# A change to a kernel

A Trainium2 kernel in Tile. Each change is traced through the code before it is run; then its result is given, and at the end why.

## The inputs

From the reference program:

~~~python
D_MODEL = 1024
BATCH = 1
SEQ = 512
DEPTH = 1
CHUNK = 64
EPS = 1e-6
ATT_HEADS = 16
ATT_KV_HEADS = 2
HEAD_DIM = 64
ATT_GROUP = ATT_HEADS // ATT_KV_HEADS
ATT_WIDTH = ATT_HEADS * HEAD_DIM
KV_WIDTH = ATT_KV_HEADS * HEAD_DIM
WINDOW = 128
WINDOW_CHUNKS = WINDOW // CHUNK
KEY_BLOCK = (WINDOW_CHUNKS + 1) * CHUNK
ROPE_DIM = HEAD_DIM // 4
ROPE_THETA = 500000.0
SG_BLOCK = 128
SG_GROUPS = 8
SG_WIDTH = 1024
SG_GROUP_WIDTH = SG_WIDTH // SG_GROUPS
N_BRANCHES = 2
IN_SIZES = [ATT_WIDTH, KV_WIDTH, KV_WIDTH, ATT_WIDTH,
            SG_WIDTH, SG_WIDTH, SG_WIDTH,
            N_BRANCHES * D_MODEL]
IN_WIDTH = int(sum(IN_SIZES))
IN_SPLITS = [int(s) for s in np.cumsum(IN_SIZES)[:-1]]
N_META = 16
D_MIX = D_MODEL
D_POOL = D_MIX // 4
POOL_WINDOWS = (2, 4, 8, 16)
POOL_GROUPS = len(POOL_WINDOWS)
POOL_GW = D_POOL // POOL_GROUPS
D_CONV = D_MIX // 4
CONV_K = 31
D_RNN = D_MIX - D_POOL - D_CONV
RG_HEADS = 8
RG_HD = D_RNN // RG_HEADS
RG_CONV_K = 4
RG_C = 8.0
def setup_inputs(seed=0):
    out = dict(first_inputs(seed))
    for name, value in second_inputs(seed + 1).items():
        if name != "x":
            out[name + "_2"] = value
    return out
def setup_inputs(seed=0):
    import zlib
    import numpy as np
    out = dict(_drawn_inputs(seed))
    spreads = {}
    factors = {'b_merge': 23.925,
     'att_sinks': 48.332,
     'sg_ln_g': 8.0,
     'sg_ln_b': 40.453,
     'convb_dw_b_2': 5.869,
     'convb_ln_g_2': 3.67,
     'convb_ln_b_2': 8.0,
     'rg_b_a_2': 62.499,
     'rg_b_x_2': 42.084,
     'sg_b': 3.02}
    for name, (base, spread) in spreads.items():
        noise = np.random.default_rng([zlib.crc32(name.encode()), seed]).standard_normal(out[name].shape)
        drawn = base * np.exp(spread * noise) if base else spread * noise
        out[name] = __import__('jax').numpy.asarray(drawn.astype(out[name].dtype))
    for name, factor in factors.items():
        out[name] = (out[name] * factor).astype(out[name].dtype)
    return out
~~~

## The kernel

This version passes the check below. Parts that the changes do not touch are left out, as marked.

~~~python
from collections import deque
from contextlib import ExitStack
import numpy as np
import concourse.bass as bass
import concourse.tile as tile
from concourse import mybir
from concourse.masks import make_identity
from concourse._compat import with_exitstack
F32 = mybir.dt.float32
F32R = mybir.dt.float32r
AF = mybir.ActivationFunctionType
ALU = mybir.AluOpType
# ... lines 13 to 15 left out
S = 512
D = 1024
NM = 16
T2 = S + NM
NEG = -1e30
C_BM, C_PS, C_DW, C_DB, C_LG, C_LB, C_RW, C_RB, C_BA, C_BX, C_LAM, C_N = (
    0, 16, 18, 80, 82, 84, 86, 102, 106, 110, 114, 118)
class Weights:
    def __init__(self, nc, pool, chunks):
        self.nc, self.pool, self.chunks = nc, pool, chunks
        self.raw_free = deque(["r0", "r1"])
        self.sets = deque([(pool, "w0"), (pool, "w1")])
        self.raw = {}
        self.ready = {}
        self.retired = set()
        self.lows = deque()
        self.n_dma = self.n_split = self.n_get = 0
    def load(self, most=9):
        while self.n_dma < len(self.chunks) and self.raw_free and self.n_dma < most + self.n_get:
            ap, a, b = self.chunks[self.n_dma]
            tag = self.raw_free.popleft()
# ... lines 37 to 40 left out
    def split(self):
        nc = self.nc
        _, a, b = self.chunks[self.n_split]
        raw, rtag = self.raw.pop(self.n_split)
        pool, tag = self.sets.popleft()
        t = pool.tile([128, 2, a, b], F32R, tag=tag, name="wsp")
        h = a // 2
        parts = (slice(0, h), slice(h, a))
        for s in parts:
            nc.scalar.activation(out=t[:, 0, s, :], in_=raw[:, s, :], func=AF.Copy)
        def low():
            for s in parts:
                nc.vector.tensor_tensor(out=t[:, 1, s, :], in0=raw[:, s, :],
                                        in1=t[:, 0, s, :].bitcast(F32), op=ALU.subtract)
            self.raw_free.append(rtag)
        self.lows.append(low)
        self.ready[self.n_split] = (t, (pool, tag))
        self.n_split += 1
    def flush(self):
        while self.lows:
            self.lows.popleft()()
# ... lines 62 to 66 left out
    def get(self):
        while self.n_split <= self.n_get:
            self.flush()
            self.load()
            self.split()
        self.flush()
        i = self.n_get
        self.n_get += 1
        t, key = self.ready.pop(i)
        return t, key
    def release(self, key):
        if key[1] not in self.retired:
            self.sets.append(key)
    def lend(self, tag):
        self.retired.discard(tag)
        self.sets.append((self.pool, tag))
    def retire(self, tag):
        self.retired.add(tag)
        self.sets = deque(k for k in self.sets if k[1] != tag)
@with_exitstack
def two_blocks_kernel(ctx: ExitStack, tc: tile.TileContext, d, out):
    nc = tc.nc
    ctx.enter_context(tc.manual_schedule())
    cp = ctx.enter_context(tc.tile_pool(name="cp", bufs=1))
    sp = ctx.enter_context(tc.tile_pool(name="sp", bufs=1))
    gbp = ctx.enter_context(tc.tile_pool(name="gbp", bufs=2))
    pp = ctx.enter_context(tc.tile_pool(name="pp", bufs=2))
    tfp = ctx.enter_context(tc.tile_pool(name="tfp", bufs=2))
    trp = ctx.enter_context(tc.tile_pool(name="trp", bufs=1))
    sm = ctx.enter_context(tc.tile_pool(name="sm", bufs=4))
    pm = ctx.enter_context(tc.tile_pool(name="pm", bufs=4, space=PSUM))
    pt = ctx.enter_context(tc.tile_pool(name="pt", bufs=2, space=PSUM))
    def slot(i, shape, dt, name):
        return sp.tile(shape, dt, tag=f"S{i}", name=name)
    def bank(shape=(128, 512)):
        return pm.tile(list(shape), F32, tag="mm", name="mm")
# ... lines 103 to 112 stand in the diff
    def ca(w, c, r=0):
        return (w[r:r + 1024, c:c + 256].rearrange("(k p) n -> p k n", p=128), 8, 256)
    def cb(w, c, r=0):
        return [(w[r + 512 * h:r + 512 * h + 512, c:c + 512].rearrange("(k p) n -> p k n", p=128), 4, 512)
                for h in range(2)]
    chunks = [ca(w_in, 1024), ca(w_in, 0), ca(w_in, 2304)]
    chunks += [ca(w_in, 256), ca(w_in, 2560), ca(w_in, 512), ca(w_in, 2816), ca(w_in, 768), ca(w_in, 3072)]
    chunks += cb(w_in, 3328) + cb(w_in, 3840)
    chunks += [ca(w_in, 4352 + 256 * i) for i in range(4)]
    chunks += [ca(w_in, 1280 + 256 * i) for i in range(4)]
    chunks += [ca(w_in, 5376 + 256 * i) for i in range(8)]
# ... lines 124 to 132 stand in the diff
        return cb(d["w_down_2"], 0, 1024 * q) + cb(d["w_down_2"], 512, 1024 * q)
    chunks += c_up(0) + c_up(1) + c_dn(0) + c_up(2) + c_dn(1) + c_up(3) + c_dn(2) + c_dn(3)
    W = Weights(nc, sp, chunks)
    pending = []
    now = [0]
    auto = [True]
    def later(fn, n=1, prio=1):
        pending.append((now[0] + n, prio, len(pending), fn))
    def tick():
        now[0] += 1
        due = sorted((e for e in pending if e[0] <= now[0]), key=lambda e: (e[0], e[1], e[2]))
        for e in due:
# ... lines 145 to 158 stand in the diff
        load(out=xt[:, t, :], in_=d["x"][t * 128:(t + 1) * 128, :])
    ident = cp.tile([128, 128], F32, name="ident")
    make_identity(nc, ident)
    cols = cp.tile([128, C_N], F32, name="cols")
    cs = gbp.tile([128, 2, 512], F32, tag="gb", name="cs")
    permf = tfp.tile([128, 512], F32, tag="tf", name="permf")
    maskf = pp.tile([128, 1024], F32, tag="p", name="maskf")
    ind = cp.tile([128, 128], F32, name="ind")
    sink = cp.tile([128, 16], F32, name="sink")
    load(out=permf[:, 0:128], in_=d["perm"])
    load(out=cs, in_=d["rope"].rearrange("a p n -> p a n"))
    load(out=maskf[64:66, :], in_=d["maskk"])
    load(out=ind[64:66, :], in_=d["ind"])
    load(out=sink, in_=d["att_sinks"].partition_broadcast(128))
    W.load()
    load(out=cols, in_=d["cols"])
    nsink = cp.tile([128, 16], F32, name="nsink")
    nh = cp.tile([128, 1], F32, name="nh")
    nc.gpsimd.memset(nh, -0.5)
    perm = cp.tile([128, 128], F32R, name="perm")
    def rstd_of(ss, n, scale=1.0 / D):
        ms = sm.tile([128, 1], F32, tag="ms", name="ms")
        nc.gpsimd.tensor_scalar(out=ms[:n], in0=ss, scalar1=scale, scalar2=EPS, op0=ALU.mult, op1=ALU.add)
        rs = sm.tile([128, 1], F32, tag="rs", name="rs")
        nc.gpsimd.tensor_tensor(out=rs[:n], in0=ms[:n], in1=nh[:n], op=ALU.pow)
        return rs
    def rms(x, n, g, dst, junk):
        ss = sm.tile([128, 1], F32, tag="ss", name="ss")
        act(out=junk, in_=x, func=AF.Square, accum_out=ss[:n])
        rs = rstd_of(ss[:n], n)
        stt(out=dst, in0=x, scalar=rs[:n], in1=g[:n], op0=ALU.mult, op1=ALU.mult)
    def tr8(nat, n, hi, lo, c0):
        t2 = bank2([128, 8, 128])
        for k in range(8):
            nc.tensor.transpose(t2[:, k, 0:n], nat[0:n, k * 128:(k + 1) * 128], ident[0:n, 0:n])
        act(out=hi[:, :, c0:c0 + n], in_=t2[:, :, 0:n], func=AF.Copy)
        tt(out=lo[:, :, c0:c0 + n], in0=t2[:, :, 0:n], in1=f32(hi[:, :, c0:c0 + n]), op=ALU.subtract)
    def split2(hi, lo, src, scale=None):
        if scale is None:
            act(out=hi, in_=src, func=AF.Copy)
            tt(out=lo, in0=src, in1=f32(hi), op=ALU.subtract)
        else:
            act(out=hi, in_=src, func=AF.Copy, scale=scale)
            stt(out=lo, in0=src, scalar=scale, in1=f32(hi), op0=ALU.mult, op1=ALU.subtract)
    def mmT(parts, w, m, xh, xl, nk=8, mid=True):
        c = slice(m * 128, m * 128 + 128)
        for k in range(nk):
            for ps, s in parts:
                mm(ps, w[:, 0, k, c], xh[:, k, s], start=(k == 0), stop=False)
                mm(ps, w[:, 0, k, c], xl[:, k, s], start=False, stop=False)
            if mid and k == nk * 3 // 4 - 1:
                tick()
        for k in range(nk):
            for ps, s in parts:
                mm(ps, w[:, 1, k, c], xh[:, k, s], start=False, stop=(k == nk - 1))
    def mmN(ps, w, k0, xh, xl, t, start, stop, nk=4, kk=None):
        c = slice(t * 128, t * 128 + 128)
        ks = list(range(nk)) if kk is None else kk
        for i, k in enumerate(ks):
            mm(ps, xh[:, k0 + k, c], w[:, 0, k, :], start=start and i == 0, stop=False)
            mm(ps, xl[:, k0 + k, c], w[:, 0, k, :], start=False, stop=False)
            mm(ps, xh[:, k0 + k, c], w[:, 1, k, :], start=False, stop=stop and i == len(ks) - 1)
    full = slice(0, 512)
    hT = slot(0, [128, 8, 512], F32R, "hTh"), slot(1, [128, 8, 512], F32R, "hTl")
    def h_norm(t):
        rms(xt[:, t, :], 128, g1, xt[:, t, :], slot(3, [128, 1024], F32, "junk"))
    def h_tr(t):
        tr8(xt[:, t, :], 128, hT[0], hT[1], t * 128)
# ... lines 227 to 235 left out
    ts(out=nsink, in0=sink, scalar1=-1.0, scalar2=None, op0=ALU.mult)
    kt = slot(4, [128, 4096], F32R, "kt")
# ... lines 238 to 240 left out
    vt = slot(7, [128, 4096], F32R, "vt")
# ... lines 242 to 250 left out
    aT = slot(2, [128, 8, 512], F32, "aT")
    uT = slot(3, [128, 8, 512], F32, "uT")
    hs = {}
    hst = [slot(5 + i, [128, 4, 2, 512], F32R, "hs") for i in range(2)]
# ... lines 255 to 257 left out
    def rope(ps, done):
        qh = trp.tile([128, T2], F32R, tag="qh", name="qh")
        ql = trp.tile([128, T2], F32R, tag="ql", name="ql")
        t1 = tfp.tile([128, 512], F32, tag="tf", name="t1")
        act(out=qh[:, full], in_=ps, func=AF.Copy)
        tt(out=t1, in0=ps, in1=cs[:, 0, :], op=ALU.mult)
        tt(out=ql[:, full], in0=ps, in1=f32(qh[:, full]), op=ALU.subtract)
        def rot():
            p2 = bank()
            mm(p2, perm, qh[:, full], start=True, stop=False)
            mm(p2, perm, ql[:, full], start=False, stop=True)
            tt(out=p2, in0=p2, in1=cs[:, 1, :], op=ALU.mult)
            tt(out=t1, in0=t1, in1=p2, op=ALU.add)
            later(lambda: done(t1), 1, 2)
        later(rot, 2, 2)
    def k_done(t1):
        for g in range(2):
            src = t1[g * 64:g * 64 + 64, :]
            act(out=KS[g * 64:g * 64 + 64, g, :], in_=src, func=AF.Copy)
            if g == 0:
                act(out=KS[64:128, 0, :], in_=src, func=AF.Copy)
            act(out=KH[0:64, g, 1:4, 0:128], in_=src[:, 0:384].rearrange("p (m k) -> p m k", m=3), func=AF.Copy)
            act(out=KH[0:64, g, 1:4, 128:256], in_=src[:, 128:512].rearrange("p (m k) -> p m k", m=3), func=AF.Copy)
# ... lines 281 to 286 left out
    def q_done(j):
        Q, jj = divmod(j, 2)
        def f(t1):
            h = hs[Q] = hst[Q % 2]
            for par in range(2):
                s = 2 * jj + par
                src = t1[par * 64:par * 64 + 64, :]
                act(out=h[0:64, s, :, :], in_=src.unsqueeze(1).to_broadcast([64, 2, 512]), func=AF.Copy)
                if par:
                    act(out=h[64:128, s, 1, :], in_=src, func=AF.Copy)
            def low():
                for par in range(2):
                    s = 2 * jj + par
                    r = slice(par * 64, par * 64 + 64)
                    tt(out=h[64:128, s, 1, :], in0=t1[r, :], in1=f32(h[r, s, 1, :]), op=ALU.subtract)
            later(low, 1, 2)
        return f
    def v_tile(ps):
        t1 = tfp.tile([128, 512], F32, tag="tf", name="vT")
        act(out=t1, in_=ps, func=AF.Copy)
        def f():
            p2 = bank([128, 4, 2, 64])
            for m in range(4):
                nc.tensor.transpose(p2[:, m, :, :].rearrange("p g c -> p (g c)"),
                                    t1[:, m * 128:m * 128 + 128], ident)
            split2(VP[:, 0, :, :, 64:128], VP[:, 1, :, :, 64:128], p2)
        later(f, 2)
    def score(Q, m):
        g, h = Q // 2, hs[Q]
        q = slice(m * 128, m * 128 + 128)
        k0 = max(m - 1, 0)
# ... lines 318 to 324 left out
        stt(out=neg, in0=mx, scalar=-0.125, in1=nsink[:, 4 * Q:4 * Q + 4], op0=ALU.mult, op1=ALU.min)
        dsk = sm.tile([128, 4], F32, tag="dsk", name="dsk")
        tt(out=dsk, in0=sink[:, 4 * Q:4 * Q + 4], in1=neg, op=ALU.add)
# ... lines 328 to 338 left out
        tt(out=den, in0=den, in1=es, op=ALU.add)
# ... lines 340 to 344 left out
    def probT(Q, m, p):
        nb = 2 if m else 1
        t2 = bank2([128, 2, 512])
# ... lines 348 to 358 left out
    def pv(Q, m):
        g = Q // 2
        k0 = max(m - 1, 0)
        nb = 2 if m else 1
        ps = bank()[:, 0:256]
# ... lines 364 to 374 left out
    halves = (slice(0, 256), slice(256, 512))
    def projT(w, m, hv=False):
        ps = bank()
# ... lines 378 to 393 left out
        ps = projT(cur["w"][0], j % 2)
# ... lines 395 to 397 left out
    w, key = W.get()
# ... lines 399 to 419 left out
    ts(out=nl, in0=lam, scalar1=-1.0, scalar2=None, op0=ALU.mult)
    tt(out=e_, in0=lam, in1=nl, op=ALU.max)
    ts(out=spl, in0=nl, scalar1=0.0, scalar2=None, op0=ALU.max)
# ... lines 423 to 447 left out
        (w0, k0), (w1, k1) = vp["w"]
        ps = bank()
# ... lines 450 to 459 left out
    fill = Uq[2:4] + Uu[2:4] + Uq[4:6] + Uu[4:6] + Uq[6:8] + Uu[6:8] + Uv
# ... lines 461 to 470 left out
    gA = gbp.tile([128, 1024], F32, tag="gb", name="gA")
    nc.sync.dma_start(out=gA, in_=d["sg_ln_g"].partition_broadcast(128))
    gB = gbp.tile([128, 1024], F32, tag="gb", name="gB")
# ... lines 474 to 477 left out
    def ln(t):
        st = sm.tile([128, 2, 6], F32, tag="st", name="st")
        for h in range(2):
            nc.vector.bn_stats(out=st[:, h, :], in_=vg[:, t, h * 512:h * 512 + 512])
        mv = sm.tile([128, 2], F32, tag="mv", name="mv")
        nc.vector.bn_aggr(out=mv, in_=st)
        rs = rstd_of(mv[:, 1:2], 128, 1.0)
        stt(out=vg[:, t, :], in0=vg[:, t, :], scalar=mv[:, 0:1], in1=gA, op0=ALU.subtract, op1=ALU.mult)
        stt(out=vg[:, t, :], in0=vg[:, t, :], scalar=rs, in1=gB, op0=ALU.mult, op1=ALU.add)
    w0, k0 = W.get()
# ... lines 488 to 498 left out
        later(lambda t=t: ln(t))
# ... lines 500 to 506 left out
    def sg_wT():
        t2 = bank2([128, 8, 128])
        for g in range(8):
            nc.tensor.transpose(t2[:, g, :], swn[:, g, :], ident)
        act(out=swT[0:64, :, :], in_=t2[0:64, :, :], func=AF.Copy)
        act(out=swT[64:128, :, 64:128], in_=t2[64:128, :, 64:128], func=AF.Copy)
        nc.gpsimd.memset(swT[64:128, :, 0:64], 0.0)
    later(sg_wT, 2)
    for m in range(8):
        act(out=uT[:, m, :], in_=uT[:, m, :], func=AF.Gelu)
    for m in range(8):
        if m % 2 == 0:
            w, key = W.get()
        ps = projT(w, m % 2)
        z = tfp.tile([128, 512], F32, tag="tf", name="zs")
        act(out=z, in_=ps, func=AF.Silu)
        tt(out=uT[:, m, :], in0=uT[:, m, :], in1=z, op=ALU.mult)
        if m % 2:
            W.release(key)
        tick()
    def mix(g):
        ps = bank()
        for n in range(4):
            mm(ps[:, n * 128:n * 128 + 128], vg[:, n, g * 128:g * 128 + 128], swT[:, g, :],
               start=True, stop=True)
        t1 = tfp.tile([128, 512], F32, tag="tf", name="mx")
        tt(out=t1.rearrange("p (n i) -> p n i", n=4), in0=ps.rearrange("p (n i) -> p n i", n=4),
           in1=sgb[:, g, :].unsqueeze(1).to_broadcast([128, 4, 128]), op=ALU.add)
        tt(out=uT[:, g, :], in0=uT[:, g, :], in1=t1, op=ALU.mult)
    ah = slot(4, [128, 8, 512], F32R, "ah")
    al = slot(6, [128, 8, 512], F32R, "al")
    for m in range(8):
        if m % 2 == 0:
            w, key = W.get()
        ps = projT(w, m % 2)
        z = tfp.tile([128, 512], F32, tag="tf", name="za")
        act(out=z, in_=ps, func=AF.Silu)
        tt(out=aT[:, m, :], in0=aT[:, m, :], in1=z, op=ALU.mult)
        split2(ah[:, m, :], al[:, m, :], aT[:, m, :])
        if m % 2:
            W.release(key)
        mix(m)
        tick()
    gT = slot(7, [128, 8, 512], F32, "ga"), slot(5, [128, 8, 512], F32, "gs")
    for m in range(16):
        if m % 2 == 0:
            w, key = W.get()
        ps = projT(w, m % 2)
        act(out=gT[m // 8][:, m % 8, :], in_=ps, func=AF.Sigmoid, bias=cols[:, C_BM + m:C_BM + m + 1])
        if m % 2:
            W.release(key)
        tick()
    sh = slot(0, [128, 8, 512], F32R, "sh")
    sl = slot(1, [128, 8, 512], F32R, "sl")
    h = slot(2, [128, 4, 1024], F32, "h")
    nc.sync.dma_start(out=h, in_=d["x"].rearrange("(t p) n -> p t n", p=128))
    for m in range(8):
        if m % 2 == 0:
            w, key = W.get()
        ps = bank()
        mmT([(ps, full)], w, m % 2, ah, al)
        tt(out=gT[0][:, m, :], in0=gT[0][:, m, :], in1=ps, op=ALU.mult)
        split2(sh[:, m, :], sl[:, m, :], uT[:, m, :])
        if m % 2:
            W.release(key)
        tick()
    gA = gbp.tile([128, 1024], F32, tag="gb", name="gF")
    nc.sync.dma_start(out=gA, in_=d["final_g"].partition_broadcast(128))
    gB = gbp.tile([128, 1024], F32, tag="gb", name="gM")
    nc.sync.dma_start(out=gB, in_=d["mix_norm_g_2"].partition_broadcast(128))
    W.lend("S3")
    yh = slot(4, [128, 8, 512], F32R, "yh")
    yl = slot(6, [128, 8, 512], F32R, "yl")
    for m in range(8):
        if m % 2 == 0:
            w, key = W.get()
        ps = bank()
        mmT([(ps, full)], w, m % 2, sh, sl)
        y = tfp.tile([128, 512], F32, tag="tf", name="y")
        tt(out=y, in0=gT[1][:, m, :], in1=ps, op=ALU.mult)
        tt(out=y, in0=gT[0][:, m, :], in1=y, op=ALU.add)
        split2(yh[:, m, :], yl[:, m, :], y)
        if m % 2:
            W.release(key)
        tick()
    rt = slot(5, [128, 4096], F32, "rawsm")
    sw = slot(7, [128, 2, 1792], F32R, "sw")
# ... lines 594 to 596 left out
    for nm, c0, nt in (("rg_w_a_2", 512, 4), ("rg_w_x_2", 1024, 4), ("pool_w_2", 1536, 2)):
        wv = d[nm].rearrange("(t e) c d -> e c t d", e=2)
        dst = rt[:, c0:c0 + nt * 128].rearrange("p (t n) -> p t n", t=nt)
        for e in range(2):
            nc.sync.dma_start(out=dst[e * 64:e * 64 + 64, :, e * 64:e * 64 + 64], in_=wv[e])
    mt = rt[:, 2048:3072]
    nc.sync.dma_start(out=mt[0:NM, :], in_=d["meta_tokens_2"])
    rt2 = rt[:, 3072:4096]
    def two_phase(xh, xl, evict):
        pss = []
        w0, k0 = W.get()
        for t in range(4):
            pss.append(bank())
            mmN(pss[t], w0, 0, xh, xl, t, True, False)
            tick()
        W.release(k0)
        w1, k1 = W.get()
        for t in range(4):
            mmN(pss[t], w1, 4, xh, xl, t, False, True)
            evict(t, 0, pss[t])
            tick()
        W.release(k1)
        w0, k0 = W.get()
        w1, k1 = W.get()
        for t in range(4):
            ps = bank()
            mmN(ps, w0, 0, xh, xl, t, True, False)
            tick()
            mmN(ps, w1, 4, xh, xl, t, False, True)
            evict(t, 1, ps)
            if t == 3:
                W.release(k0)
                W.release(k1)
# ... lines 630 to 637 stand in the diff
    later(meta, 4)
    def ev_o(t, half, ps):
        c = slice(half * 512, half * 512 + 512)
        tt(out=h[:, t, c], in0=h[:, t, c], in1=ps, op=ALU.add)
        if half:
            ht = h[:, t, :]
            s1 = sm.tile([128, 1], F32, tag="ss", name="s1")
            s2 = sm.tile([128, 1], F32, tag="s2", name="s2")
            act(out=rt2, in_=ht, func=AF.Square, accum_out=s1)
            tt(out=ht, in0=ht, in1=gA, op=ALU.mult)
            act(out=rt2, in_=ht, func=AF.Square, accum_out=s2)
            r1_ = rstd_of(s1, 128)
            nc.gpsimd.tensor_scalar(out=s2, in0=s2, scalar1=r1_, scalar2=r1_, op0=ALU.mult, op1=ALU.mult)
            r2_ = rstd_of(s2, 128)
            rr = sm.tile([128, 1], F32, tag="rr", name="rr")
            nc.gpsimd.tensor_tensor(out=rr, in0=r1_, in1=r2_, op=ALU.mult)
            def fin():
                nat = pp.tile([128, 1024], F32, tag="p", name="nat")
# ... lines 656 to 662 stand in the diff
    A = slice(0, NM + 256)
    B = slice(NM + 256, T2)
    R = slice(NM, T2)
    cv = slot(5, [128, 3392], F32, "cv")
    glu = cv[:, 0:1088].rearrange("p (j n) -> p j n", j=2)
# ... lines 668 to 675 stand in the diff
        if k == 0:
# ... lines 677 to 689 stand in the diff
        return t2
    wg = W.get(), W.get()
    for s in (A, B):
        n = s.stop - s.start
        for i in range(4):
            ps = bank()[:, 0:n]
            m = i % 2
            mmT([(ps, s)], wg[i // 2][0], m, u2[0], u2[1], mid=False)
            if i < 2:
# ... lines 699 to 706 stand in the diff
    cxt = slot(4, [128, 3200], F32, "cxt")
    cx = cxt[:, 0:2128].rearrange("p (j n) -> p j n", j=4)
    ppl = cxt[:, 2128:3184].rearrange("p (j n) -> p j n", j=2)
# ... lines 710 to 715 stand in the diff
        t2 = proj2(w, j % 2)
        for i, s in ((0, A), (1, B)):
            n = s.stop - s.start
# ... lines 719 to 773 stand in the diff
        cg.append(c)
        for m in range(2):
# ... lines 776 to 834 stand in the diff
            o = t2[:, hf, :]
            n = slice(hf * 512, hf * 512 + 512)
            for k in range(2):
# ... lines 838 to 931 stand in the diff
        fT[q] = tuple(slot(i, [128, 8, 512], F32R, "f") for i in fslots[q])
        fh, fl = fT[q]
        def fin(m, ps):
            r = tfp.tile([128, 512], F32, tag="tf", name="r")
            act(out=r, in_=ps, func=AF.Relu)
            act(out=fh[:, m, :], in_=r, func=AF.Square)
            tt(out=r, in0=r, in1=r, op=ALU.mult)
            tt(out=fl[:, m, :], in0=r, in1=f32(fh[:, m, :]), op=ALU.subtract)
        m = 0
        if q == 0:
            ws = [W.get(), W.get()]
            pss = [bank() for _ in range(4)]
            for s in halves:
                for i in range(4):
                    mmT([(pss[i][:, s], s)], ws[i // 2][0], i % 2, u3[0], u3[1], mid=False)
                    if s is halves[1]:
                        fin(i, pss[i])
                    tick()
            for _, key in ws:
                W.release(key)
            m = 4
        while m < 8:
            if m % 2 == 0:
                w, key = W.get()
            ps = bank()
            mmT([(ps, full)], w, m % 2, u3[0], u3[1])
            fin(m, ps)
            if m % 2:
                W.release(key)
            tick()
            m += 1
    def down(q):
        fh, fl = fT.pop(q)
        def ev(t, half, ps):
            c = slice(half * 512, half * 512 + 512)
            tt(out=h[:, t, c], in0=h[:, t, c], in1=ps, op=ALU.add)
            if q == 3 and half:
                nat = pp.tile([128, 1024], F32, tag="p", name="nat")
                rms(h[:, t, :], 128, gB, h[:, t, :], nat)
# ... lines 971 to 1017 left out
_WHOLE = ["x", "norm_g", "w_in", "att_sinks", "sg_w", "sg_b", "sg_ln_g", "sg_ln_b", "w_att_out", "w_sg_out",
          "w_o", "w_in_2", "pool_w_2", "convb_pw_w_2", "rg_w_a_2", "rg_w_x_2", "w_out_2", "mix_norm_g_2",
          "mlp_norm_g_2", "w_up_2", "w_down_2"]
_PLAIN = ["final_g", "meta_tokens_2", "final_norm_g_2"]
def kernel(**inputs):
# ... lines 1023 to 1028 left out
    arrays["cols"] = _cols(a)
# ... lines 1030 to 1032 left out
    for n, v in arrays.items():
        v = np.ascontiguousarray(v)
        feed[f"in_{n}_dram"] = v
        d[n] = nc.dram_tensor(f"in_{n}_dram", v.shape, mybir.dt.from_np(v.dtype), kind="ExternalInput").ap()
# ... lines 1037 to 1041 left out
~~~

## The check

Each version is built for the chip and then run in the instruction-level simulator with its race detector on. The run must end, and the outputs must be finite and agree with the reference within bounds. A version can fail by a data race, a semaphore race, a deadlock, NaN or inf, wrong values, a read of memory that it has not written, or a refusal by the build. The simulator fills memory that was never written with NaN and refuses most reads of bytes that still belong to an earlier tile. Tile gives a tile its slot at its first write; tiles of one tag take their slots in the order in which the code first writes them, while other ready work may be reordered; a deadlock over slots is found when the kernel is built.

## Change 1, to the kernel above

~~~diff
--- before.py
+++ after.py
@@ -103,10 +103,25 @@
     def bank2(shape):
         return pt.tile(list(shape), F32, tag="t2", name="t2")
     act = nc.scalar.activation
-    tt = nc.vector.tensor_tensor
-    ts = nc.vector.tensor_scalar
-    stt = nc.vector.scalar_tensor_tensor
-    mm = nc.tensor.matmul
+    est = {"pe": 0.0, "dve": 0.0}
+    fillers = []
+    def vec(f):
+        def g(**k):
+            n = 1
+            for x in k["out"].shape[1:]:
+                n *= x
+            est["dve"] = max(est["dve"], est["pe"]) + 60 + 1.04 * n
+            return f(**k)
+        return g
+    tt = vec(nc.vector.tensor_tensor)
+    ts = vec(nc.vector.tensor_scalar)
+    stt = vec(nc.vector.scalar_tensor_tensor)
+    def mm(out, lhsT, rhs, start, stop):
+        n = 1
+        for x in rhs.shape[1:]:
+            n *= x
+        est["pe"] += n * 0.42 + 1
+        nc.tensor.matmul(out, lhsT, rhs, start=start, stop=stop)
     def f32(ap):
         return ap.bitcast(F32)
     w_in, w_in2 = d["w_in"], d["w_in_2"]
@@ -124,9 +139,9 @@
     chunks += [ca(d["w_att_out"], 256 * i) for i in range(4)]
     chunks += [ca(d["w_sg_out"], 256 * i) for i in range(4)]
     chunks += cb(d["w_o"], 0) + cb(d["w_o"], 512)
-    chunks += [ca(w_in2, c) for c in (512, 256, 1280, 1536, 768, 1024, 0)]
+    chunks += [ca(w_in2, c) for c in (512, 256, 1280, 1536, 0, 768, 1024)]
     chunks += [(d["w_out_2"][r:r + 256, :].rearrange("(k p) n -> p k n", p=128), 2, 1024)
-               for r in (512, 768, 0, 256)]
+               for r in (0, 512, 768, 256)]
     def c_up(q):
         return [ca(d["w_up_2"], 1024 * q + 256 * i) for i in range(4)]
     def c_dn(q):
@@ -145,14 +160,17 @@
             pending.remove(e)
         for e in due:
             e[3]()
+        est["dve"] += 2300 * len(W.lows)
         W.flush()
+        for f in fillers:
+            f()
         if auto[0]:
             W.pump()
     load = nc.sync.dma_start
     xt = slot(2, [128, 4, 1024], F32, "xt")
     for t in range(2):
         load(out=xt[:, t, :], in_=d["x"][t * 128:(t + 1) * 128, :])
-    g1 = gbp.tile([128, 1024], F32, tag="gb", name="g1")
+    g1 = gbp.tile([128, 1056], F32, tag="gb", name="g1")[:, 0:1024]
     load(out=g1, in_=d["norm_g"].partition_broadcast(128))
     W.load(1)
     for t in range(2, 4):
@@ -630,8 +648,8 @@
             tick()
     u2 = slot(0, [128, 8, T2], F32R, "u2h"), slot(1, [128, 8, T2], F32R, "u2l")
     natm = pp.tile([128, 1024], F32, tag="p", name="natm")
+    rms(mt[0:NM, :], NM, gB, natm[0:NM, :], rt2[0:NM, :])
     def meta():
-        rms(mt[0:NM, :], NM, gB, natm[0:NM, :], rt2[0:NM, :])
         tr8(natm, NM, u2[0], u2[1], 0)
         act(out=sw[:, 0, :], in_=rt[:, 0:1792], func=AF.Copy)
         tt(out=sw[:, 1, :], in0=rt[:, 0:1792], in1=f32(sw[:, 0, :]), op=ALU.subtract)
@@ -656,7 +674,7 @@
                 stt(out=nat, in0=ht, scalar=rr, in1=gB, op0=ALU.mult, op1=ALU.mult)
                 ts(out=ht, in0=ht, scalar1=r1_, scalar2=None, op0=ALU.mult)
                 later(lambda: tr8(nat, 128, u2[0], u2[1], NM + t * 128), 2)
-            later(fin)
+            later(fin, 2)
     two_phase(yh, yl, ev_o)
     W.retire("S3")
     W.retire("S3")
@@ -668,8 +686,10 @@
     acc = cv[:, 1088:2112].rearrange("p (j n) -> p j n", j=2)
     sg = cv[:, 2112:3168].rearrange("p (j n) -> p j n", j=2)
     nc.gpsimd.memset(glu[:, :, 0:16], 0.0)
-    taps = deque()
-    def tap(j, hf, k):
+    taps = deque((j, hf, k) for hf in range(2) for j in range(2) for k in range(31))
+    ready = [0]
+    def tap():
+        j, hf, k = taps.popleft()
         src = glu[:, j, 2 + k + hf * 256:2 + k + hf * 256 + 256]
         dst = acc[:, j, halves[hf]]
         wk = cols[:, C_DW + 31 * j + k:C_DW + 31 * j + k + 1]
@@ -677,13 +697,11 @@
             ts(out=dst, in0=src, scalar1=wk, scalar2=cols[:, C_DB + j:C_DB + j + 1], op0=ALU.mult, op1=ALU.add)
         else:
             stt(out=dst, in0=src, scalar=wk, in1=dst, op0=ALU.mult, op1=ALU.add)
-    for hf in range(2):
-        for j in range(2):
-            for k in range(31):
-                taps.append((j, hf, k))
-    def conv(n):
-        for _ in range(min(n, len(taps))):
-            tap(*taps.popleft())
+    def fill():
+        while taps and len(taps) > 124 - ready[0] and est["dve"] < est["pe"] + 2600:
+            tap()
+    fillers.append(fill)
+    est["dve"] = est["pe"]
     def proj2(w, m):
         t2 = bank2([128, 2, 512])
         mmT([(t2[:, 0, 0:272], A), (t2[:, 1, 0:256], B)], w, m, u2[0], u2[1])
@@ -699,8 +717,7 @@
                 act(out=sg[:, m, s], in_=ps, func=AF.Sigmoid)
             else:
                 tt(out=glu[:, m, 16 + s.start:16 + s.stop], in0=ps, in1=sg[:, m, s], op=ALU.mult)
-            if s is B:
-                conv(6)
+                ready[0] += 31
             tick()
     for _, key in wg:
         W.release(key)
@@ -710,6 +727,33 @@
     nc.gpsimd.memset(cx[:, :, 0:4], 0.0)
     r0 = slot(6, [128, 2, 4, T2], F32, "r0")
     xc, ra = r0[:, 0], r0[:, 1]
+    xs = {}
+    r1 = {}
+    def conv4(j):
+        for k in range(3):
+            stt(out=xc[:, j, :], in0=cx[:, j, 1 + k:1 + k + T2],
+                scalar=cols[:, C_RW + 4 * j + k:C_RW + 4 * j + k + 1], in1=xc[:, j, :],
+                op0=ALU.mult, op1=ALU.add)
+    def g_hi(j):
+        if j in (1, 2):
+            t = gbp.tile([128, 2, T2], F32R, tag="gb", name="xs")
+            xs[j] = t[:, 0, :], t[:, 1, :]
+        else:
+            xs[j] = (trp.tile([128, T2], F32R, tag="qh", name="xh"), trp.tile([128, T2], F32R, tag="ql", name="xl"))
+        act(out=xs[j][0], in_=xc[:, j, :], func=AF.Copy)
+    def g_lo(j):
+        tt(out=xs[j][1], in0=xc[:, j, :], in1=f32(xs[j][0]), op=ALU.subtract)
+    def g_mm(j):
+        xh, xl = xs.pop(j)
+        for c0, cb_, dst in ((512, C_BA, ra), (1024, C_BX, r1["ri"])):
+            c = slice(c0 + j * 128, c0 + j * 128 + 128)
+            t2 = bank2([128, 2, 512])
+            for i, s in ((0, A), (1, B)):
+                ps = t2[:, i, 0:s.stop - s.start]
+                mm(ps, sw[:, 0, c], xh[:, s], start=True, stop=False)
+                mm(ps, sw[:, 0, c], xl[:, s], start=False, stop=False)
+                mm(ps, sw[:, 1, c], xh[:, s], start=False, stop=True)
+                act(out=dst[:, j, s], in_=ps, func=AF.Sigmoid, bias=cols[:, cb_ + j:cb_ + j + 1])
     for j in range(4):
         if j % 2 == 0:
             w, key = W.get()
@@ -719,55 +763,100 @@
             act(out=cx[:, j, 4 + s.start:4 + s.stop], in_=t2[:, i, 0:n], func=AF.Copy)
             act(out=xc[:, j, s], in_=t2[:, i, 0:n], func=AF.Identity,
                 scale=cols[:, C_RW + 4 * j + 3:C_RW + 4 * j + 4], bias=cols[:, C_RB + j:C_RB + j + 1])
-        conv(7)
-        for k in range(3):
-            stt(out=xc[:, j, :], in0=cx[:, j, 1 + k:1 + k + T2],
-                scalar=cols[:, C_RW + 4 * j + k:C_RW + 4 * j + k + 1], in1=xc[:, j, :],
-                op0=ALU.mult, op1=ALU.add)
+        later(lambda j=j: conv4(j), 2)
+        later(lambda j=j: g_hi(j), 3 if j < 3 else 4)
+        later(lambda j=j: g_lo(j), 4 if j < 3 else 5)
+        later(lambda j=j: g_mm(j), (8, 7, 6, 6)[j])
         if j % 2:
             W.release(key)
         tick()
-    r1 = slot(3, [128, 2, 4, T2], F32, "r1")
-    ri, rm = r1[:, 0], r1[:, 1]
-    def g_split(j):
-        xh = trp.tile([128, T2], F32R, tag="qh", name="xh")
-        xl = trp.tile([128, T2], F32R, tag="ql", name="xl")
-        split2(xh, xl, xc[:, j, :])
-        later(lambda: g_mm(j, xh, xl))
-    def g_mm(j, xh, xl):
-        for c0, cb_, dst in ((512, C_BA, ra), (1024, C_BX, ri)):
-            c = slice(c0 + j * 128, c0 + j * 128 + 128)
-            t2 = bank2([128, 2, 512])
-            for i, s in ((0, A), (1, B)):
-                ps = t2[:, i, 0:s.stop - s.start]
-                mm(ps, sw[:, 0, c], xh[:, s], start=True, stop=False)
-                mm(ps, sw[:, 0, c], xl[:, s], start=False, stop=False)
-                mm(ps, sw[:, 1, c], xh[:, s], start=False, stop=True)
-                act(out=dst[:, j, s], in_=ps, func=AF.Sigmoid, bias=cols[:, cb_ + j:cb_ + j + 1])
-        if j < 3:
-            g_split(j + 1)
-        else:
-            later(rg1)
+    t_ = slot(3, [128, 2, 4, T2], F32, "r1")
+    r1["ri"], r1["rm"] = t_[:, 0], t_[:, 1]
+    ri, rm = t_[:, 0], t_[:, 1]
+    two = (slice(0, 2), slice(2, 4))
     def rg1():
         for j in range(4):
             act(out=rm[:, j, :], in_=ra[:, j, :], func=AF.Tanh, scale=ncl[:, j:j + 1])
             act(out=ra[:, j, :], in_=ra[:, j, :], func=AF.Exp, scale=cl[:, j:j + 1])
-        for j in (0, 2):
-            c = slice(j, j + 2)
+        for c in two:
             tt(out=ri[:, c, :], in0=ri[:, c, :], in1=xc[:, c, :], op=ALU.mult)
             act(out=xc[:, c, :], in_=ra[:, c, :], func=AF.Square)
+    def rg2():
+        for c in two:
             stt(out=rm[:, c, :], in0=xc[:, c, :], scalar=1.0, in1=rm[:, c, :], op0=ALU.add, op1=ALU.mult)
-        later(rg2, 2)
-    def rg2():
-        for j in (0, 2):
-            c = slice(j, j + 2)
             act(out=rm[:, c, :], in_=rm[:, c, :], func=AF.Sqrt)
+    def rg3():
+        for c in two:
             tt(out=ri[:, c, :], in0=ri[:, c, :], in1=rm[:, c, :], op=ALU.mult)
-            for i in (j, j + 1):
+            for i in range(c.start, c.stop):
                 nc.vector.tensor_tensor_scan(out=xc[:, i, :], data0=ra[:, i, :], data1=ri[:, i, :], initial=0.0,
                                              op0=ALU.mult, op1=ALU.add)
-    g_split(0)
+                est["dve"] += 1150
+    def gate(j):
+        return cg[j // 2][:, j % 2, :]
+    def rg4():
+        for j in range(4):
+            act(out=gate(j), in_=gate(j), func=AF.Gelu_apprx_tanh)
+    def rg5():
+        for j in range(4):
+            tt(out=gate(j), in0=gate(j), in1=xc[:, j, R], op=ALU.mult)
+            act(out=y2[0][:, 4 + j, :], in_=gate(j), func=AF.Copy)
+    def rg6():
+        for j in range(4):
+            tt(out=y2[1][:, 4 + j, :], in0=gate(j), in1=f32(y2[0][:, 4 + j, :]), op=ALU.subtract)
+        W.lend("S6")
+        W.lend("S3")
+    def win(dst, src, n, lo_):
+        tt(out=dst[:, lo_:T2], in0=src[:, lo_:T2], in1=src[:, lo_ - n:T2 - n], op=ALU.add)
+    wa, wb = sg[:, 0, :], sg[:, 1, :]
+    pooled = {}
+    def pool_sum(m):
+        u = ppl[:, m, :]
+        win(wa, u, 1, 1)
+        win(wb, wa, 2, 3)
+        both = (wa, 2), (wb, 4)
+        if m:
+            win(wa, wb, 4, 7)
+            win(wb, wa, 8, 15)
+            both = (wa, 8), (wb, 16)
+        o = tfp.tile([128, 512], F32, tag="tf", name="pooled")
+        for e, (s, n) in enumerate(both):
+            p0 = slice(64 * e, 64 * e + 64)
+            stt(out=o[p0, :], in0=s[p0, R], scalar=1.0 / n, in1=u[p0, R], op0=ALU.mult, op1=ALU.subtract)
+        xh = trp.tile([128, T2], F32R, tag="qh", name="ph")
+        act(out=xh[:, full], in_=o, func=AF.Copy)
+        pooled[m] = o, xh
+    def pool_lo(m):
+        o, xh = pooled[m]
+        xl = trp.tile([128, T2], F32R, tag="ql", name="pl")
+        tt(out=xl[:, full], in0=o, in1=f32(xh[:, full]), op=ALU.subtract)
+        pooled[m] = xh, xl
+    def pool_mm(m):
+        xh, xl = pooled[m]
+        ps = bank()
+        c = slice(1536 + m * 128, 1536 + m * 128 + 128)
+        mm(ps, sw[:, 0, c], xh[:, full], start=True, stop=False)
+        mm(ps, sw[:, 0, c], xl[:, full], start=False, stop=False)
+        mm(ps, sw[:, 1, c], xh[:, full], start=False, stop=True)
+        act(out=ppl[:, m, 0:512], in_=ps, func=AF.Copy, scale=cols[:, C_PS + m:C_PS + m + 1])
+    def pool_out(m):
+        split2(y2[0][:, m, :], y2[1][:, m, :], ppl[:, m, 0:512])
+    w, key = W.get()
+    for m in range(2):
+        t2 = proj2(w, m)
+        for i, s in ((0, A), (1, B)):
+            act(out=ppl[:, m, s], in_=t2[:, i, 0:s.stop - s.start], func=AF.Copy)
+        if m == 0:
+            later(rg1, 3)
+            later(rg2, 5)
+            later(rg3, 6)
+        later(lambda m=m: pool_sum(m), (4, 5)[m])
+        later(lambda m=m: pool_lo(m), (5, 6)[m])
+        later(lambda m=m: pool_mm(m), (6, 7)[m], 0)
+        tick()
+    W.release(key)
     cg = []
+    y2 = []
     for jj in range(2):
         w, key = W.get()
         c = pp.tile([128, 2, 512], F32, tag="p", name="cg")
@@ -776,59 +865,15 @@
             ps = bank()
             mmT([(ps, R)], w, m, u2[0], u2[1])
             act(out=c[:, m, :], in_=ps, func=AF.Copy)
-            conv(8)
+            if jj == 1 and m == 1:
+                y2 += [slot(0, [128, 8, 512], F32R, "y2h"), slot(1, [128, 8, 512], F32R, "y2l")]
+                rg4()
+                rg5()
+                pool_out(0)
+                pool_out(1)
+                later(rg6)
             tick()
         W.release(key)
-    w, key = W.get()
-    y2 = []
-    for m in range(2):
-        t2 = proj2(w, m)
-        for i, s in ((0, A), (1, B)):
-            act(out=ppl[:, m, s], in_=t2[:, i, 0:s.stop - s.start], func=AF.Copy)
-        if m == 0:
-            for j in range(4):
-                g = cg[j // 2][:, j % 2, :]
-                act(out=g, in_=g, func=AF.Gelu_apprx_tanh)
-        else:
-            y2 += [slot(0, [128, 8, 512], F32R, "y2h"), slot(1, [128, 8, 512], F32R, "y2l")]
-            for j in range(4):
-                g = cg[j // 2][:, j % 2, :]
-                tt(out=g, in0=g, in1=xc[:, j, R], op=ALU.mult)
-                split2(y2[0][:, 4 + j, :], y2[1][:, 4 + j, :], g)
-        tick()
-    W.release(key)
-    def win(dst, src, n, lo_):
-        tt(out=dst[:, lo_:T2], in0=src[:, lo_:T2], in1=src[:, lo_ - n:T2 - n], op=ALU.add)
-    wa, wb = sg[:, 0, :], sg[:, 1, :]
-    def pool_sum(m):
-        u = ppl[:, m, :]
-        win(wa, u, 1, 1)
-        win(wb, wa, 2, 3)
-        two = (wa, 2), (wb, 4)
-        if m:
-            win(wa, wb, 4, 7)
-            win(wb, wa, 8, 15)
-            two = (wa, 8), (wb, 16)
-        xh = trp.tile([128, T2], F32R, tag="qh", name="ph")
-        xl = trp.tile([128, T2], F32R, tag="ql", name="pl")
-        o = tfp.tile([128, 512], F32, tag="tf", name="pooled")
-        for e, (s, n) in enumerate(two):
-            p0 = slice(64 * e, 64 * e + 64)
-            stt(out=o[p0, :], in0=s[p0, R], scalar=1.0 / n, in1=u[p0, R], op0=ALU.mult, op1=ALU.subtract)
-        split2(xh[:, full], xl[:, full], o)
-        later(lambda: pool_mm(m, xh, xl))
-    def pool_mm(m, xh, xl):
-        ps = bank()
-        c = slice(1536 + m * 128, 1536 + m * 128 + 128)
-        mm(ps, sw[:, 0, c], xh[:, full], start=True, stop=False)
-        mm(ps, sw[:, 0, c], xl[:, full], start=False, stop=False)
-        mm(ps, sw[:, 1, c], xh[:, full], start=False, stop=True)
-        split2(y2[0][:, m, :], y2[1][:, m, :], ps, cols[:, C_PS + m:C_PS + m + 1])
-    W.lend("S6")
-    gA = gbp.tile([128, 1024], F32, tag="gb", name="gL")
-    nc.sync.dma_start(out=gA, in_=d["mlp_norm_g_2"].partition_broadcast(128))
-    gB = gbp.tile([128, 1024], F32, tag="gb", name="gE")
-    nc.sync.dma_start(out=gB, in_=d["final_norm_g_2"].partition_broadcast(128))
     def mm_out(t2, w, k0, t, start, stop):
         c = slice(t * 128, t * 128 + 128)
         for hf in range(2):
@@ -838,94 +883,121 @@
                 mm(o, y2[0][:, k0 + k, c], w[:, 0, k, n], start=start and k == 0, stop=False)
                 mm(o, y2[1][:, k0 + k, c], w[:, 0, k, n], start=False, stop=False)
                 mm(o, y2[0][:, k0 + k, c], w[:, 1, k, n], start=False, stop=stop and k == 1)
-    def ln_back(hf, t, xn):
-        t2 = cvp[hf]
+    cb = {}
+    def cv_in(hf):
+        pn = bank([128, 2, 2, 128])
+        for t in range(2):
+            o = hf * 256 + t * 128
+            for j in range(2):
+                nc.tensor.transpose(pn[:, t, j, :], acc[:, j, o:o + 128], ident)
+        pn = pn.rearrange("p t j c -> p t (j c)")
+        mvs = []
+        for t in range(2):
+            st = sm.tile([128, 6], F32, tag="st1", name="st1")
+            nc.vector.bn_stats(out=st, in_=pn[:, t, :])
+            mv = sm.tile([128, 2], F32, tag="mv", name="mv")
+            nc.vector.bn_aggr(out=mv, in_=st)
+            mvs.append((mv, rstd_of(mv[:, 1:2], 128, 1.0)))
+            est["dve"] += 500
+        cb[hf] = pn, mvs
+    def cv_norm(hf):
+        pn, mvs = cb[hf]
+        xn = tfp.tile([128, 2, 256], F32, tag="tf", name="xn")
+        for t in range(2):
+            ts(out=xn[:, t, :], in0=pn[:, t, :], scalar1=mvs[t][0][:, 0:1], scalar2=mvs[t][1],
+               op0=ALU.subtract, op1=ALU.mult)
+        cb[hf] = xn
+    def cv_back(hf):
+        xn = cb[hf]
+        t2 = bank([128, 2, 256])
         for j in range(2):
-            nc.tensor.transpose(t2[:, j, t * 128:t * 128 + 128], xn[:, j * 128:j * 128 + 128], ident)
-        if t == 1:
-            xh = trp.tile([128, 2, 256], F32R, tag="qh", name="sh")
-            xl = trp.tile([128, 2, 256], F32R, tag="ql", name="sl")
-            for j in range(2):
-                a = acc[:, j, halves[hf]]
-                act(out=a, in_=t2[:, j, :], func=AF.Silu, scale=cols[:, C_LG + j:C_LG + j + 1],
-                    bias=cols[:, C_LB + j:C_LB + j + 1])
-                split2(xh[:, j, :], xl[:, j, :], a)
-            later(lambda: pw(hf, xh, xl))
-    cvp = {}
-    def ln_t(hf, t):
-        if t == 0:
-            cvp[hf] = bank([128, 2, 256])
-        pn = bank()[:, 0:256]
-        o = hf * 256 + t * 128
+            for t in range(2):
+                nc.tensor.transpose(t2[:, j, t * 128:t * 128 + 128], xn[:, t, j * 128:j * 128 + 128], ident)
+        xh = trp.tile([128, 2, 256], F32R, tag="qh", name="sh")
         for j in range(2):
-            nc.tensor.transpose(pn[:, j * 128:j * 128 + 128], acc[:, j, o:o + 128], ident)
-        st = sm.tile([128, 6], F32, tag="st1", name="st1")
-        nc.vector.bn_stats(out=st, in_=pn)
-        mv = sm.tile([128, 2], F32, tag="mv", name="mv")
-        nc.vector.bn_aggr(out=mv, in_=st)
-        rs = rstd_of(mv[:, 1:2], 128, 1.0)
-        xn = tfp.tile([128, 512], F32, tag="tf", name="xn")[:, 0:256]
-        ts(out=xn, in0=pn, scalar1=mv[:, 0:1], scalar2=rs, op0=ALU.subtract, op1=ALU.mult)
-        later(lambda: ln_back(hf, t, xn))
-    def pw(hf, xh, xl):
+            a = acc[:, j, halves[hf]]
+            act(out=a, in_=t2[:, j, :], func=AF.Silu, scale=cols[:, C_LG + j:C_LG + j + 1],
+                bias=cols[:, C_LB + j:C_LB + j + 1])
+        act(out=xh, in_=acc[:, :, halves[hf]], func=AF.Copy)
+        cb[hf] = xh
+    def cv_lo(hf):
+        xl = trp.tile([128, 2, 256], F32R, tag="ql", name="sl")
+        tt(out=xl, in0=acc[:, :, halves[hf]], in1=f32(cb[hf]), op=ALU.subtract)
+        cb[hf] = cb[hf], xl
+    def cv_pw(hf):
+        xh, xl = cb[hf]
+        ps = bank([128, 2, 256])
         for m in range(2):
-            ps = bank()[:, 0:256]
             i = 0
             for j in range(2):
                 c = slice(j * 256 + m * 128, j * 256 + m * 128 + 128)
                 for wl, x_ in ((0, xh), (0, xl), (1, xh)):
-                    mm(ps, sw[:, wl, c], x_[:, j, :], start=(i == 0), stop=(i == 5))
+                    mm(ps[:, m, :], sw[:, wl, c], x_[:, j, :], start=(i == 0), stop=(i == 5))
                     i += 1
-            split2(y2[0][:, 2 + m, halves[hf]], y2[1][:, 2 + m, halves[hf]], ps)
-    wo = [W.get() for _ in range(3)]
-    W.lend("S3")
-    pool_sum(0)
+        act(out=y2[0][:, 2:4, halves[hf]], in_=ps, func=AF.Copy)
+        cb[hf] = ps
+    def cv_out(hf):
+        tt(out=y2[1][:, 2:4, halves[hf]], in0=cb[hf], in1=f32(y2[0][:, 2:4, halves[hf]]), op=ALU.subtract)
+    cv_steps = (cv_in, cv_norm, cv_back, cv_lo, cv_pw, cv_out)
+    def first_half():
+        for i, f in enumerate(cv_steps):
+            later(lambda f=f: f(0), 2 + i, 0)
+    wo = []
     for t in range(4):
+        if t == 1:
+            while len(taps) > 62:
+                tap()
+            first_half()
         t2 = bank2([128, 2, 512])
-        for i, k0 in enumerate((4, 6, 0)):
+        for i, k0 in enumerate((0, 4, 6)):
+            if t == 0:
+                wo.append(W.get())
             mm_out(t2, wo[i][0], k0, t, i == 0, i == 2)
-            if t == 0 and i == 0:
-                tick()
-                pool_sum(1)
-                tick()
-                tick()
-            if t == 0 and i == 1:
-                tick()
-            conv(6)
             tick()
         tt(out=h[:, t, :], in0=h[:, t, :], in1=t2.rearrange("p a n -> p (a n)"), op=ALU.add)
-        if t == 1:
-            for i in range(2):
-                ln_t(0, i)
     for _, key in wo:
         W.release(key)
-    conv(len(taps))
-    for t in range(2):
-        ln_t(1, t)
-    u3 = slot(4, [128, 8, 512], F32R, "u3h"), None
+    while taps:
+        tap()
+    fillers.clear()
+    gA = gbp.tile([128, 1024], F32, tag="gb", name="gL")
+    nc.sync.dma_start(out=gA, in_=d["mlp_norm_g_2"].partition_broadcast(128))
+    gB = gbp.tile([128, 1024], F32, tag="gb", name="gE")
+    nc.sync.dma_start(out=gB, in_=d["final_norm_g_2"].partition_broadcast(128))
+    while pending:
+        tick()
     wd, kd = W.get()
     def last(t):
         t2 = bank2([128, 2, 512])
         mm_out(t2, wd, 2, t, True, True)
         tt(out=h[:, t, :], in0=h[:, t, :], in1=t2.rearrange("p a n -> p (a n)"), op=ALU.add)
-        nat = pp.tile([128, 1024], F32, tag="p", name="nat")
-        rms(h[:, t, :], 128, gA, nat, nat)
-        return nat
-    nats = [last(0)]
-    tick()
-    nats.append(last(1))
-    tick()
-    tick()
-    tick()
-    u3 = u3[0], slot(5, [128, 8, 512], F32R, "u3l")
-    tr8(nats[0], 128, u3[0], u3[1], 0)
-    nats.append(last(2))
-    tr8(nats[1], 128, u3[0], u3[1], 128)
-    nats.append(last(3))
+    nats = {}
+    def u_norm(t):
+        nats[t] = pp.tile([128, 1024], F32, tag="p", name="nat")
+        rms(h[:, t, :], 128, gA, nats[t], nats[t])
+    def u_tr(t):
+        tr8(nats.pop(t), 128, u3[0], u3[1], t * 128)
+    cv_in(1)
+    last(0)
+    cv_norm(1)
+    u_norm(0)
+    last(1)
+    cv_back(1)
+    cv_lo(1)
+    cv_pw(1)
+    cv_out(1)
+    u_norm(1)
+    u3 = slot(4, [128, 8, 512], F32R, "u3h"), slot(5, [128, 8, 512], F32R, "u3l")
+    u_tr(0)
+    last(2)
+    u_tr(1)
+    u_norm(2)
+    last(3)
+    u_norm(3)
     W.release(kd)
     W.retire("S3")
-    later(lambda: tr8(nats[2], 128, u3[0], u3[1], 256), 3)
-    later(lambda: tr8(nats[3], 128, u3[0], u3[1], 384), 4)
+    later(lambda: u_tr(2), 3)
+    later(lambda: u_tr(3), 4)
     fT = {}
     fslots = {0: (3, 7), 1: (0, 1), 2: (3, 7), 3: (0, 1)}
     def up(q):
~~~

### Trace

1. The hunks in order.
 - Wrappers `vec` and `mm`: adds the estimates `est` and the list `fillers`.
 - Chunk order: `w_in2` becomes (512,256,1280,1536,0,768,1024); `w_out_2` becomes (0,512,768,256).
 - `tick`: runs the fillers after `W.flush()`.
 - `g1`: tag gb widened to 1056 fp32.
 - Meta `rms` moved before `two_phase`; `fin` now comes 2 ticks later.
 - Taps: a queue gated by `ready`, writing `acc` in S5.
 - Recurrence: `conv4`, `g_hi`, `g_lo`, `g_mm` on S6, S3, gb, qh, ql and t2.
 - `rg1` to `rg6`, then the pooling functions, on S6, S3, `sg`, `ppl` and `y2`.
 - Gate projection placed after pooling; `rg6` lends S6 and S3.
 - Convolution tail `cv_*`; `wo` taken in order 0, 4, 6; `last`, `u_norm`, `u_tr` rearranged.

2. Wrappers. `vec` reads `k["out"].shape`, and every printed `tt`, `ts` and `stt` call passes `out=` by keyword. `mm` receives its three operands by position and `start`, `stop` by name. The calls that are left out cannot be judged. The printed ones fit.

3. Chunks. The consumers are `wg` (512, 256), the j loop (1280, 1536), pooling (0), then the gates (768, 1024). `mm_out` uses k0 = 0, 4, 6, then `wd` uses 2; rows 0, 512, 768, 256 divided by 128 give 0, 4, 6, 2. Both orders agree with their consumers.

4. Tag gb. `xs` is 2 × 528 × 4 = 4224 bytes, and `g1` is 1056 × 4 = 4224 bytes. The widened slot holds it exactly, at a cost of 128 bytes per slot.

5. Is `u2` complete when it is read? Let `ev_o(3,1)` run at tick N. The tick that closes `two_phase` is N+1. `fin(3)` runs at N+2, after `i=0` of range A, and its `tr8` at N+4, after `i=2`. Range B starts after N+5. For range A, `fin(1)` runs at N-2 and its `tr8` at N, before the first A matmul. `meta` runs at the fourth tick of `two_phase`, with `natm` already written by the moved `rms`. All columns exist before they are read.

6. Taps. `ready[0] += 31` sits in the `else` branch, taken for i=2,3 in A and B: 31, 62, 93, 124. The first unlocked tap is (j=0, hf=0, k=0). The last tap of hf=0 (k=30) reads columns 32 to 287, and A has written 16 to 287 over the memset of 0 to 15. The last tap of hf=1 reads up to column 543, written by B. The guard `len(taps) > 124 - ready[0]` keeps each read behind its write.

7. How many ticks does one j trip take? `proj2` calls `mmT(...)` with its default `mid=True`; with nk=8, `k == nk * 3 // 4 - 1` is k=5, so one tick falls inside the projection. The loop ends with another. With `now` = J when j=0 registers, j=1 registers at J+2, j=2 at J+4 and j=3 at J+6.

8. Due ticks from the `later` lines:
 - j=0: conv4 J+2, g_hi J+3, g_lo J+4, g_mm J+8.
 - j=1: J+4, J+5, J+6, g_mm J+9.
 - j=2: J+6, J+7, J+8, g_mm J+10.
 - j=3: conv4 J+8, g_hi J+10, g_lo J+11, g_mm J+6+6 = J+12.
 The loop's last tick is J+7, so `r1["ri"]` is set before `g_mm(0)` looks it up at J+8. For qh and ql, j=3 takes them at J+10 and J+11, after `g_mm(0)` has read them.

9. When does `rg1` run? After j=3 the tick is J+7. Pooling m=0 calls `proj2`, whose middle tick is J+8, and only then does `later(rg1, 3)` register it, for J+11. The ticks that follow are J+9 (end of m=0), J+10 (middle of m=1) and J+11 (end of m=1). Does `g_mm(3)` come no later than that? It is due at J+12, the middle tick of the first gate projection. `tick` calls only entries with `e[0] <= now[0]`, so at J+11 `g_mm(3)` stays pending. Priority orders entries only within one due tick and cannot bring it forward.

10. What `rg1` reads at J+11. Its j=3 trip issues `act(out=rm[:, 3, :], in_=ra[:, 3, :], func=AF.Tanh, ...)`. The only writer of `ra[:, j, s]` is the Sigmoid in `g_mm(j)`. Rows 0, 1 and 2 were written at J+8, J+9 and J+10; row 3 has no writer yet. The same call then multiplies `ri[:, 2:4, :]`, whose row 3 also comes only from `g_mm(3)`.

11. Could something else have filled or ordered those bytes? `ra` is `r0[:, 1]`, a new tile in S6 whose earlier writes are to `xc` and to rows 0 to 2 of `ra`. The slot last belonged to `yl`. Dependencies follow accesses already issued, so a write issued later cannot satisfy this read. The Trainium skill's "PSUM — Partial Sum Buffer" page calls the ScalarE queue strict FIFO, and here both the Tanh and the late Sigmoid are ScalarE instructions, Tanh first. The read meets bytes that `r0` never wrote.

12. A second effect in the same tick. The tie key is `len(pending)` at registration. At J+6 five entries remain (g_mm 0, 1, 2, g_hi 2, g_lo 2), so `g_lo(3)` gets 7. At P = J+8 five remain (g_mm 1, 2, 3, g_hi 3, g_lo 3), so `rg1` gets 5. `rg1` therefore runs before `g_lo(3)` and puts the Square into `xc[:, 2:4, :]`, and `g_lo(3)` subtracts from a squared value. This is a value fault, met after the read of step 10.

13. Remaining places. `rg2` at J+13 and `rg3` at J+14 follow `g_mm(3)`. Pooling 0 runs at J+12, 13, 14 and pooling 1 at J+15, 16, 17; `pool_out` runs at J+18, after both. `pool_sum(0)` and `g_mm(3)` both get index 8 at J+12, and the stable sort keeps `g_mm(3)` first, so qh is read before it is reused. `rg6` at J+19 lends S6 and S3 after the last reads of `xc`, `ra`, `ri` and `rm`, so the third `wo` set has a tag. In the tail, the ticks of the `wo` loop finish half 0 before `wd` is read, and `cv_out(1)` precedes `last(2)`. No earlier failure appears here.

14. Forecast. The read of `ra[:, 3, :]` one tick before `g_mm(3)` first writes it is fixed by the tick counts and holds on every schedule. It precedes the squared-`xc` fault in program order. The simulator should refuse it as bytes still belonging to the earlier S6 tile; had they never been written, they would be NaN.

Verdict before the run: it reads memory that it has not written, or goes out of bounds (chance of passing: 4 in 100).

### Result

The version read memory that it had not written, or went out of bounds.

~~~text
RuntimeError: Attempt to read data for sbuf tensor r1_4688 (id: 391) accessed memory that's potentially conflicting with
  - wsp_3917 (line 46, id: 341)
~~~

## Trying a fix

Steps 9 and 10 found it: `r1_4688` is the S3 tile `t_`, `wsp_3917` its earlier owner, and the read is row 3 of `ri[:, 2:4, :]`. `later(rg1, 3)` is at fault; `rg1` must share J+12 at priority 2, behind `g_mm(3)`, which also cures step 12.

~~~diff
--- before.py
+++ after.py
@@ -848,5 +848,5 @@
             act(out=ppl[:, m, s], in_=t2[:, i, 0:s.stop - s.start], func=AF.Copy)
         if m == 0:
-            later(rg1, 3)
+            later(rg1, 4, 2)
             later(rg2, 5)
             later(rg3, 6)
~~~

At J+12 the sort runs `g_mm(3)` and `pool_sum(0)` at priority 1, then `rg1`, so rows 3 of `ra` and `ri` are written and `g_lo(3)` has read `xc` unsquared. `rg2` and `rg3` keep J+13 and J+14, ahead of `rg5`. `rg1` takes no tile, so no slot count changes. The remaining risks are a fault later in the rearranged tail that this one hid, and taps that move slightly with `est`. Chance of passing: 86 in 100.

The patched version passed the check.

The pass confirms that `rg1` behind `g_mm(3)` closes the read and that no further fault stops the simulator; the patched version was not run on a chip. The patch cures the order and gives up one tick of head start for `rg1`. "`rg1` must share J+12 at priority 2" is too strong: by the code, J+13 would also be behind `g_mm(3)`, with `rg2` and `rg3` kept behind it.

## Why change 1 failed

For most reads, a tile's bytes may be read only after a write of that tile which is issued earlier; Tile derives a wait from accesses already issued and does not derive one for a later access. The rule on foreign bytes comes from the check, the order from the code. Before the change the last `g_mm` itself called `later(rg1)`. A chip would be harmed (not run): row 3 would use stale data, and the late Sigmoid would overwrite the product in `ri`.

The trace in hindsight. The forecast was right on the verdict. Step 9 decided it: J+11 against J+12, recounted and correct. Step 10 also named the `ri` multiply, which the message fits. Its words "The only writer" overlook the Exp in `rg1`, which also writes each row of `ra`, but only after the Tanh has read it, so the conclusion stands.

Step 14 is false on the tile: "bytes still belonging to the earlier S6 tile". The tile in the message is in S3, which had been lent to the weights. Step 11 followed only `ra` and did not ask who held S3. The Tanh on `ra` row 3 has the same fault but waits behind six Tanh and Exp calls on ScalarE, so VectorE likely reached `ri` first.

Step 12's second fault recounts correctly (keys 7 and 5); it was not run on its own. The patched version lacks it, since `rg1` is due at J+12 and `g_lo(3)` at J+11. Its pass supports, in the simulator, the closed doubts on taps, `u2` and the slot for the third `wo` set.

To carry over. When a change replaces a chained call (the last `g_mm` starting `rg1`) by fixed tick delays, count the absolute due tick of the last producer and of its consumer, including the tick inside each projection and the tie order within one tick, and check every row the consumer reads.
